# A change to a kernel

A Trainium2 kernel in raw Bass. Each change is traced through the code before it is run; then its result is given, and at the end why.

## The inputs

From the reference program:

~~~python
D_MODEL = 1024
BATCH = 1
SEQ = 256
DEPTH = 2
D_FF = 2816
DN_HEADS = 4
DN_HEAD_DIM = 128
DN_KEY_DIM = DN_HEADS * DN_HEAD_DIM
DN_VAL_DIM = DN_HEADS * DN_HEAD_DIM
DN_CONV = 4
DN_CHUNK = 64
CV_CHANNELS = 512
CV_KERNEL = 31
MLA_HEADS = 4
MLA_Q_LORA = 384
MLA_KV_LORA = 256
MLA_NOPE = 128
MLA_ROPE = 64
MLA_V = 128
ATTN_BLOCK = 128
ROPE_THETA = 10000.0
N_BRANCHES = 3
DEEPNORM_ALPHA = (2 * DEPTH) ** 0.25
DEEPNORM_BETA = (8 * DEPTH) ** -0.25
NORM_EPS = 1e-5
IN_SIZES = (DN_KEY_DIM, DN_KEY_DIM, DN_VAL_DIM, DN_VAL_DIM, DN_HEADS, DN_HEADS,
            2 * CV_CHANNELS, MLA_Q_LORA, MLA_KV_LORA, MLA_ROPE, N_BRANCHES * D_MODEL)
D_IN = sum(IN_SIZES)
N_MIXERS = 2
CONV_WIDTH = 3
ATTN_GROUPS = ((128, 1), (512, 4), (2048, 16))
N_GROUPS = len(ATTN_GROUPS)
HEADS_PER_GROUP = 5
HEAD_DIM = 64
ATTN_WIDTH = N_GROUPS * HEADS_PER_GROUP * HEAD_DIM
N_EXPERTS = 8
TOP_K = 2
D_FF_EXPERT = 2816
RMS_EPS = 1e-6
N_EVEN = (DEPTH + 1) // 2
N_ODD = DEPTH // 2
def setup_inputs(seed=0):
    out = dict(first_inputs(seed))
    for name, value in second_inputs(seed + 1).items():
        if name != "x":
            out[name + "_2"] = value
    return out
def setup_inputs(seed=0):
    import zlib
    import numpy as np
    out = dict(_drawn_inputs(seed))
    spreads = {}
    factors = {'b_gate': 8.0,
     'dn_a_log': 2.888,
     'dn_norm_w': 18.223,
     'cv_glu_b': 7.794,
     'cv_dw_b': 6.033,
     'cv_ln_g': 8.0,
     'cv_ln_b': 8.0,
     'cv_b_pw2': 4.579,
     'mla_q_norm_w': 8.0,
     'mla_kv_norm_w': 8.0}
    for name, (base, spread) in spreads.items():
        noise = np.random.default_rng([zlib.crc32(name.encode()), seed]).standard_normal(out[name].shape)
        drawn = base * np.exp(spread * noise) if base else spread * noise
        out[name] = jnp.asarray(drawn.astype(out[name].dtype))
    for name, factor in factors.items():
        out[name] = (out[name] * factor).astype(out[name].dtype)
    return out
~~~

## The kernel

This version passes the check below. Parts that the changes do not touch are left out, as marked.

~~~python
from contextlib import ExitStack
import numpy as np
import concourse.bass as bass
from concourse import mybir
F32 = mybir.dt.float32
F32R = mybir.dt.float32r
I32 = mybir.dt.int32
ALU = mybir.AluOpType
ACT = mybir.ActivationFunctionType
AX = mybir.AxisListType
P = 128
SEQ, D, DEPTH = 256, 1024, 2
TT = SEQ // P
KD = D // P
# ... lines 15 to 53 left out
    + [("z", [("w_in", 0, D, C_Z, 520)]),
       ("lora", [("w_in", 0, D, C_CQ, PANEL)]),
       ("lora", [("w_in", 0, D, C_CQ + PANEL, C_GATE - C_CQ - PANEL)])]
    + [("gate", [("w_in", 0, D, C_GATE + PANEL * i, PANEL)]) for i in range(GATE_PANELS)]
    + [("cv_out", [("cv_w_pw2", 0, CV, 0, D)]),
       ("dn_out", [("dn_w_o", 0, HEADS * HD, 0, D)]),
       ("mla_up", [("mla_w_uq", 0, QL, 0, HEADS * (NOPE + ROPE)), ("mla_w_ukv", 0, KVL, 0, HEADS * (NOPE + VD))]),
       ("mla_out", [("mla_w_o", 0, HEADS * VD, 0, D)]),
       ("out", [("w_out", 0, D // 2, 0, D)]),
       ("out", [("w_out", D // 2, D // 2, 0, D)])])
SECOND_PANELS = (
    [("conv_in", [("conv_w_in_2", 0, D, PANEL * i, PANEL)]) for i in range(6)]
    + [("conv_out", [("conv_w_out_2", 0, D // 2, 0, D)]), ("conv_out", [("conv_w_out_2", D // 2, D // 2, 0, D)])]
    + [("qk", [("attn_w_qkv_2", 0, D, PANEL * i, min(PANEL, 2 * AW - PANEL * i))]) for i in range(4)]
    + [("v", [("attn_w_qkv_2", 0, D, 2 * AW + 480 * i, 480)]) for i in range(2)]
    + [("attn_out", [("attn_w_o_2", 0, PANEL, 0, D)]),
       ("attn_out", [("attn_w_o_2", PANEL, 384, 0, D), ("attn_w_o_2", 896, 64, 0, D)])])
assert len(MIXER_PANELS) == MIX_USES
E_WIDTH, E_STEPS = 512, 6
E_LOADS = 3 * E_STEPS
E_START = (512, 0, 1024, 1536, 2048, 2560)
E_WORDS = KD * E_WIDTH
# ... lines 76 to 89 stand in the diff
PANEL_WORDS = max(sum(-(-rows // P) * cols for _, rows, cols in [(m, r, c) for m, _, r, _, c in pieces])
                  for _, pieces in MIXER_PANELS + SECOND_PANELS)
def landed(use):
    return 16 * sum(len(MIXER_PANELS[u][1]) for u in range(use % 2, use + 1, 2))
LANDED_LAYER = [landed(MIX_USES - 2), landed(MIX_USES - 1)]
def landed_second(use):
    return DEPTH * LANDED_LAYER[use % 2] + 16 * sum(len(SECOND_PANELS[u][1]) for u in range(use % 2, use + 1, 2))
E_IN = [16 * E_AT] * 3 + [16 * 2 * DEPTH * MOD_UNITS] + [landed_second(len(SECOND_PANELS) - 2), landed_second(len(SECOND_PANELS) - 1)]
assert len(SECOND_PANELS) % 2 == 0
def build(nc, a, out):
    with ExitStack() as ctx:
        def sb(name, shape, dt=F32):
            return ctx.enter_context(nc.sbuf_tensor(name, shape, dt))
        def sem(name):
            return ctx.enter_context(nc.semaphore(name))
        def v3(tile, at, *dims):
            n = int(np.prod(dims))
            piece = tile[:, at:at + n]
            if len(dims) == 1:
                return piece
            names = "abcd"[:len(dims)]
            return piece.rearrange(f"p ({' '.join(names)}) -> p {' '.join(names)}", **dict(zip(names, dims)))
# ... lines 112 to 158 left out
        def parts(at, step, *dims):
            return [v3(ffn_arena, at + j * step, *dims) for j in range(2)]
# ... lines 161 to 163 left out
        slot_x_parts, slot_unit_parts = parts(18432, 1024, KD, P), parts(20480, 512, E_WIDTH // P, P)
# ... lines 165 to 167 left out
        def expert_tile(name, rest=False):
            dims = expert_shape(name)
            if name == "d5":
                return v3(mod_rest if rest else mod_sum, 1024, *dims)
            at = E_WORDS // 2 if name == "u5" else E_SLOT[name] * E_WORDS
# ... lines 173 to 281 left out
        gate_in, up_in, down_in, mod_in = sem("gate_in"), sem("up_in"), sem("down_in"), sem("mod_in")
        gate_done, up_done, down_done = sem("gate_done"), sem("up_done"), sem("down_done")
        gate_high, up_high, down_high = sem("gate_high"), sem("up_high"), sem("down_high")
# ... lines 285 to 290 left out
        panel_used = sem("panel_used")
# ... lines 292 to 332 left out
        expert_used, expert_hi, expert_lo = gate_done, gate_high, gate_low
        out_ready, stored = sem("out_ready"), sem("stored")
        def expert_done(i, name, before=False):
            return i * E_LOADS + load_number(name) + 1 - (E_LOADS if before else 0)
        block = ctx.enter_context(nc.Block())
        @block.sync
        def _(sp):
# ... lines 340 to 423 left out
            with sp.Fori(0, DEPTH) as l:
# ... lines 425 to 431 left out
                for use, (_, pieces) in enumerate(MIXER_PANELS):
# ... lines 433 to 437 left out
            for use, (name, pieces) in enumerate(SECOND_PANELS):
                panel_load(pieces, DEPTH * MIX_USES + use, use % 2)
                if name == "conv_out" and use == 7:
                    ffn_loads(by_k(a["ffn_w_gate_2"][0]), by_k(a["ffn_w_up_2"][0]), by_k(a["ffn_w_down_2"][0]), DEPTH * FFN_LAYER)
            first = [a[name][0, 0:1].rearrange("o (k p) n -> p (o k) n", p=P) for name in ("moe_w_gate_2", "moe_w_up_2")]
            c = slice(E_START[0], E_START[0] + E_WIDTH)
            sp.wait_ge(panel_used, 2 + DEPTH * MIX_USES + len(SECOND_PANELS))
            sp.dma_start(expert_tile("g0"), first[0][:, :, c]).then_inc(expert_in[E_SLOT["g0"]], 16)
            sp.wait_ge(grow_done, 4)
            sp.dma_start(expert_tile("u0"), first[1][:, :, c]).then_inc(expert_in[E_SLOT["u0"]], 16)
            sp.wait_ge(plan_ready, 1)
            last_item = sp.value_load(plan[0:1, ITEMS:ITEMS + 1], min_val=3, max_val=ITEMS - 2)
            def expert(i):
                e = sp.value_load(plan[0:1, i:i + 1] if isinstance(i, int) else plan[0:1, bass.ds(i, 1)], min_val=0, max_val=NE - 1)
                return [a[name][0, bass.ds(e, 1)].rearrange("o (k p) n -> p (o k) n", p=P)
                        for name in ("moe_w_gate_2", "moe_w_up_2", "moe_w_down_2")]
            def expert_fetch(i, name, sources):
                s = int(name[1])
                sp.wait_ge(expert_used, E_BASE + expert_done(i, E_AFTER[name], E_ORDER.index(E_AFTER[name]) >= E_ORDER.index(name)))
                source = sources["gud".index(name[0])]
                c = slice(E_START[s], E_START[s] + expert_cols(s))
                src = source[:, c.start // P:c.stop // P, :] if name[0] == "d" else source[:, :, c]
# ... lines 460 to 472 stand in the diff
            for t in range(TT):
                sp.wait_ge(out_ready, t + 1)
                sp.dma_start(out[0, t * P:(t + 1) * P, :], H[:, t, :]).then_inc(stored, 16)
            sp.wait_ge(stored, 16 * TT)
        @block.gpsimd
        def _(pool):
            def keep(tile, op, pattern, base, step, fill):
                pool.drain()
                nc.gpsimd.affine_select(out=tile, in_=tile, pattern=pattern, compare_op=op, fill=fill, base=base,
                                        channel_multiplier=step)
            nc.gpsimd.memset(ident[:], 0.0)
            keep(ident[:], ALU.not_equal, [[-1, P]], 0, 1, 1.0)
            pool.drain().then_inc(const_ready, 1)
            for tile, value in ((ones, 1.0), (causal, 0.0), (prefix, 1.0), (strict, 1.0), (same, 1.0), (in_chunk, 0.0), (level, 1.0)):
                nc.gpsimd.memset(tile[:], value)
            nc.gpsimd.memset(glu_pad[:, :, 0:32], 0.0)
            for j in range(HALF):
                nc.gpsimd.memset(small[:, 160 + j:161 + j], float(np.float32(10000.0) ** np.float32(-j / HALF)))
            keep(causal[:], ALU.is_ge, [[-1, P]], 0, 1, MASKED)
            keep(prefix[:], ALU.is_ge, [[1, P]], 0, -1, 0.0)
            keep(strict[:], ALU.is_ge, [[-1, P]], -1, 1, 0.0)
# ... lines 494 to 541 left out
        def ffn_in(bank, weights):
            for f in range(FB):
                for k in range(KD):
                    last = split_mm(banks[:, bank, f * SEQ:(f + 1) * SEQ], [w[:, k, f * P:(f + 1) * P] for w in weights],
# ... lines 546 to 572 left out
        def ffn_down(pe, n, s, first=False, final=False, units=unit_parts, weights=down_parts, width=SEQ):
            pe.wait_ge(down_low, n + s + 2)
            pe.wait_ge(act_ready, n + s + 1)
            for f in range(FB):
                for t in range(width // P):
                    last = down_block(units, weights, f, t, first and f == 0, final and f == FB - 1)
            last.then_inc(down_done, 1)
        def ffn_pe(pe, n, f):
            pe.wait_ge(x_low, f * 2 + 2)
            ffn_gate(pe, n, 0)
            ffn_up(pe, n, 0)
            ffn_gate(pe, n, 1)
            ffn_up(pe, n, 1)
            ffn_down(pe, n, 0, first=True)
            with pe.Fori(2, NS - 1) as s:
                ffn_gate(pe, n, s)
                ffn_up(pe, n, s)
                ffn_down(pe, n, s - 1)
            ffn_gate(pe, n, NS - 1)
            ffn_up(pe, n, NS - 1)
            ffn_down_last(pe, n)
        def gather_pe(pe, i):
            pe.wait_ge(pick_ready, i + 1)
            for b in range(KD):
                for t in range(TT):
# ... lines 598 to 622 stand in the diff
            blocks = expert_cols(s) // P
            for c in range(2):
                for f in range(blocks):
                    last = split_mm(banks[:, c, :], [u[:, f, :] for u in slot_unit_parts], [v[:, f, c * 512:(c + 1) * 512] for v in w],
# ... lines 627 to 633 stand in the diff
            pe.wait_ge(weigh_ready, i + 1)
            pe.wait_ge(sum_done, i * 2 + 2)
            for t in range(TT):
                last = turn(banks[:, 2, t * P:(t + 1) * P], weigh[:, t, :])
            last.then_inc(weigh_turned, 1)
            expert_turn_pe(pe, 0, at)
            expert_up_pe(pe, i, 1, at + 2)
            expert_down_pe(pe, i, 0, at)
            for s in range(2, E_STEPS):
# ... lines 643 to 656 stand in the diff
                pe.wait_ge(x_ready, i + 2)
            for t in range(TT):
# ... lines 659 to 666 stand in the diff
        def mod_pe(pe, m, blocks=range(24)):
            pe.wait_ge(mod_summed, m + 1)
            for b in blocks:
                last = mm(banks[:, 0, b:b + 1], mod_sum[:, b * P:(b + 1) * P], ones[:, 0:1], start=True, stop=True)
            if blocks[-1] == 23:
                last.then_inc(mod_col_done, 1)
        def turn_h(pe, done, mod=None, fill=0):
            for t in range(TT):
                if t == 1 and mod is not None:
                    mod_pe(pe, mod, range(16))
                elif t == 1 and fill:
                    spin(5, fill)
                pe.wait_ge(norm_done, done + t + 1)
                for half in range(2):
                    for j in range(4):
                        b = 4 * half + j
                        last = turn(banks[:, (6, 4)[t] + half, j * P:(j + 1) * P], H[:, t, b * P:(b + 1) * P])
                    last.then_inc(turned, 1)
            if mod is not None:
                mod_pe(pe, mod, range(16, 24))
        act_fn = nc.scalar.activation
        def panel_high(act, n, s, landed_, done, tile, weights, high):
            act.wait_ge(landed_, (n + s) * 16 + 16)
            act.wait_ge(done, n + s + 1)
            for half in halves(tile):
                act_fn(weights[0][:, half, :], tile[:, half, :], ACT.Copy).then_inc(high, 1)
        def halves(tile):
            k = tile.shape[1] // 2
            return slice(0, k), slice(k, 2 * k)
        def gate_act(act, n, s):
            panel_high(act, n, s, gate_in, gate_done, gate_w, gate_parts, gate_high)
        def up_act(act, n, s):
            panel_high(act, n, s, up_in, up_done, up_w, up_parts, up_high)
        def down_act(act, n, s):
            panel_high(act, n, s, down_in, down_done, down_w, down_parts, down_high)
        def turned_tile(t):
            bank = (6, 4)[t]
            return banks[:, bank:bank + 2, :].rearrange("p h (j c) -> p (h j) c", j=4)
        def turned_act(act, before):
            for t in range(TT):
# ... lines 707 to 713 stand in the diff
            act.wait_ge(gate_done, n + s + 2)
            act.wait_ge(unit_ready, n + s + 1)
            act_fn(ffn_tmp[:, 0:width], banks[:, 4, 0:width], ACT.Silu).then_inc(silu_done, 1)
        def ffn_act(act, n):
            def step(s, final=False):
                silu_act(act, n, s, FB * SEQ)
                if final:
                    panel_high(act, n, s, down_in, gate_done, down_w, last_down_parts, down_high)
                else:
                    gate_act(act, n, s + 1)
                    up_act(act, n, s + 1)
                    down_act(act, n, s)
                act.wait_ge(unit_ready, n + s + 2)
                act_fn((last_unit_parts if final else unit_parts)[0], act_t, ACT.Copy).then_inc(unit_high, 1)
            up_act(act, n, 0)
# ... lines 729 to 742 stand in the diff
            act_fn(ffn_tmp[:, 0:width], banks[:, 4, 0:width], ACT.Silu).then_inc(silu_done, 1)
        def expert_unit_act(act, s, step):
            blocks = expert_cols(s) // P
            act.wait_ge(turned, E_TURNED + step + 1 - E_AT)
            act_fn(slot_unit_parts[0][:, 0:blocks, :], banks[:, 3, 0:blocks * P].rearrange("p (f c) -> p f c", f=blocks),
                   ACT.Copy).then_inc(unit_high, 1)
        def expert_act(act, i, weigh_act, gathered_act, slots_act, last=False):
            at = E_AT + i * E_STEPS
            expert_high_act(act, i, "u1")
            expert_high_act(act, i, "d0")
            weigh_act(i)
            for s in range(1, E_STEPS - 1):
                expert_silu_act(act, i, s, at + s, expert_cols(s))
                expert_unit_act(act, s - 1, at + s - 1)
                expert_high_act(act, i, f"g{s + 1}")
# ... lines 758 to 776 stand in the diff
        def std_act(act, m, eps):
            for t in range(TT):
                act.wait_ge(var_ready, m * TT - TT + t + 1)
                act_fn(spread[:, t, 0:1], moments[:, t, 1:2], ACT.Sqrt, bias=eps).then_inc(std_ready, 1)
        def ht_act(act, before):
            for i in range(4):
                t, half = i // 2, i % 2
                act.wait_ge(turned, before + i + 1)
                act_fn(HT[:, 4 * half:4 * half + 4, t * P:(t + 1) * P],
                       banks[:, (6, 4)[t] + half, :].rearrange("p (b c) -> p b c", b=4), ACT.Copy).then_inc(ht_ready, 1)
        tt, ts, stt = nc.vector.tensor_tensor, nc.vector.tensor_scalar, nc.vector.scalar_tensor_tensor
        def wide(ap, *dims):
            if len(dims) == 2:
                return ap.rearrange("p (a o) -> p a o", o=1).to_broadcast([P, *dims])
            return ap.rearrange("p (a b o) -> p a b o", b=dims[1], o=1).to_broadcast([P, *dims])
        def mod_vec(dve, m, j, cols):
            dve.wait_ge(mod_in, (m * MOD_UNITS + j) * 16 + 16)
            ts(mod_sum[:, cols], mod_w[:, 0, :], misc_col[:, 0:1], None, ALU.mult)
            for k in range(1, KD):
                dve.drain()
                stt(mod_sum[:, cols], mod_w[:, k, :], misc_col[:, k:k + 1], mod_sum[:, cols], ALU.mult, ALU.add)
            dve.drain().then_inc(mod_used, 1)
        def panel_low(dve, n, s, high, tile, weights, low):
            for i, half in enumerate(halves(tile)):
                dve.wait_ge(high, (n + s) * 2 + i + 1)
# ... lines 802 to 809 left out
        def x_low_vec(dve, f, x=x_parts, width=SEQ):
            for i, half in enumerate(halves(HT)):
# ... lines 812 to 822 left out
        def ffn_vec(dve, n, m=None):
            def step(s, final=False):
                if not final:
                    gate_vec(dve, n, s + 1)
                if m is not None and not final:
                    mod_vec(dve, m, s + 1, bass.ds(s * MOD_COLS + MOD_COLS, MOD_COLS))
                elif m is not None:
                    mod_vec(dve, m, NS, slice(NS * MOD_COLS, 3 * D))
                    dve.drain().then_inc(mod_summed, 1)
                dve.drain()
                if final:
                    panel_low(dve, n, s, down_high, down_w, last_down_parts, down_low)
                unit_vec(dve, n, s, FB * SEQ)
                if not final:
                    up_vec(dve, n, s + 1)
                    down_vec(dve, n, s)
                units = last_unit_parts if final else unit_parts
                dve.wait_ge(unit_high, n + s + 1)
                tt(units[1], act_t, units[0].bitcast(F32), ALU.subtract).then_inc(act_ready, 1)
            up_vec(dve, n, 0)
            if m is not None:
                mod_vec(dve, m, 0, slice(0, MOD_COLS))
# ... lines 845 to 856 stand in the diff
            tt(ffn_tmp[:, E_WIDTH:E_WIDTH + width], ffn_tmp[:, 0:width], banks[:, 5, 0:width], ALU.mult).then_inc(unit_ready, 1)
        def expert_rest_vec(dve, s, step):
            blocks = expert_cols(s) // P
            dve.wait_ge(unit_high, step + 1)
            tt(slot_unit_parts[1][:, 0:blocks, :], banks[:, 3, 0:blocks * P].rearrange("p (f c) -> p f c", f=blocks),
               slot_unit_parts[0][:, 0:blocks, :].bitcast(F32), ALU.subtract).then_inc(act_ready, 1)
        def expert_vec(dve, i, last=False):
            at = E_AT + i * E_STEPS
            expert_low_vec(dve, i, "u1")
            expert_low_vec(dve, i, "d0")
            for s in range(1, E_STEPS - 1):
                expert_rest_vec(dve, s - 1, at + s - 1)
                expert_low_vec(dve, i, f"g{s + 1}")
                expert_unit_vec(dve, i, s, at + s, expert_cols(s))
                expert_low_vec(dve, i, f"u{s + 1}")
# ... lines 872 to 882 stand in the diff
                expert_low_vec(dve, i + 1, "g1")
                expert_unit_vec(dve, i, 0, at + E_STEPS, E_WIDTH)
        def layer_norm(dve, m, scale, whole):
            for t in range(TT):
                if t == 0:
                    dve.wait_ge(tile_done, m)
                else:
                    dve.wait_ge(*whole)
                stt(H[:, t, :], H[:, t, :], scale, acc[:, t, :], ALU.mult, ALU.add)
                dve.drain()
                for half in range(2):
                    nc.vector.bn_stats(stats[:, t, half, :], H[:, t, half * 512:(half + 1) * 512])
                dve.drain()
                nc.vector.bn_aggr(moments[:, t, :], stats[:, t, :, :])
                dve.drain().then_inc(var_ready, 1)
                dve.wait_ge(norm_in, m * 32)
                stt(H[:, t, :], H[:, t, :], moments[:, t, 0:1], row_g[:], ALU.subtract, ALU.mult)
                dve.wait_ge(std_ready, m * TT - TT + t + 1)
                nc.vector.reciprocal(spread[:, t, 1:2], spread[:, t, 0:1])
                dve.drain()
                stt(H[:, t, :], H[:, t, :], spread[:, t, 1:2], row_b[:], ALU.mult, ALU.add).then_inc(norm_done, 1)
        def mixer_pe(pe, l):
# ... lines 905 to 911 left out
            def project(tile, c, bank, half):
                for k in range(KD):
                    last = mm(bank[:, half * SEQ:(half + 1) * SEQ], tile[:, k, c:c + P], HT[:, k, :], start=k == 0, stop=k == KD - 1)
                return last
            def projection(use, first_pair):
                tile = v3(panel_ready(use), 0, KD, PANEL)
                for j in range(2):
                    bank = pair_bank(first_pair + j)
                    for half in range(2):
                        last = project(tile, (2 * j + half) * P, bank, half)
# ... lines 922 to 1100 left out
            for b in range(QB + KVB):
                bank = (0, 0, 1, 2, 2)[b]
                at = (0, SEQ, 0, 0, SEQ)[b]
                for t in range(TT):
                    last = turn(banks[:, bank, at + t * P:at + (t + 1) * P], lora[:, t, b * P:(b + 1) * P])
# ... lines 1106 to 1182 left out
        def mixer_act(act, l):
            def copy(out, src):
                return act_fn(out, src, ACT.Copy)
# ... lines 1186 to 1306 left out
            for b in range(QB + KVB):
                bank, at = (0, 0, 1, 2, 2)[b], (0, SEQ, 0, 0, SEQ)[b]
                dst = cqT[:, b, :] if b < QB else ckvT[:, b - QB, :]
                last = act_fn(dst, banks[:, bank, at:at + SEQ], ACT.Identity, scale=pcol[:, ROW_QN + b:ROW_QN + b + 1], bias=0.0)
# ... lines 1311 to 1323 left out
            for h in range(HEADS):
                for i, tile in enumerate((first_s, second_s)):
# ... lines 1326 to 1587 left out
        def _(pe):
# ... lines 1589 to 1721 left out
                                  start=k == 0, stop=k == KD - 1)
                if t == 0:
                    last.then_inc(tile_done, 1)
            pe.drain().then_inc(mix_done, 1)
            pe.drain().then_inc(panel_used, 2)
            norm_pe(3)
            for t in range(TT):
                for k in range(KD):
                    last = mm(banks[:, 6, t * NE:(t + 1) * NE], HT[:, k, t * P:(t + 1) * P], router[:, k, :], start=k == 0, stop=k == KD - 1)
            last.then_inc(route_done, 1)
            spin(5, 3)
            pe.wait_ge(chosen_ready, 1)
            for t in range(TT):
                mm(banks[:, 7, t * NE:(t + 1) * NE], prefix[:], chosen[:, t, :], start=True, stop=t == 0)
                if t:
                    mm(banks[:, 7, t * NE:(t + 1) * NE], ones[:], chosen[:, 0, :], start=False, stop=True)
            for t in range(TT):
                mm(banks[:, 7, 16:16 + NE], ones[:], chosen[:, t, :], start=t == 0, stop=t == TT - 1)
            mm(banks[:, 6, 0:P], ones[:], prefix[:], start=True, stop=True).then_inc(counted, 1)
            spin(5, 10)
            pe.wait_ge(plan_ready, 1)
            last_item = pe.value_load(plan[0:1, ITEMS:ITEMS + 1], min_val=3, max_val=ITEMS - 2)
# ... lines 1744 to 1750 stand in the diff
        @block.scalar
        def _(act):
            act.drain().then_inc(silu_done, 1)
            act.wait_ge(setup_turned, 1)
            act_fn(mod_bias[:], banks[:, 3, 0:P], ACT.Copy)
            act_fn(misc_col[:, 0:8], banks[:, 3, P:P + 8], ACT.Silu)
            act_fn(misc_col[:, 8:32], banks[:, 3, P + 8:P + 32], ACT.Copy)
            act_fn(small[:, 320:324], banks[:, 3, 160:164], ACT.Copy).then_inc(col_ready, 1)
            with act.Fori(0, DEPTH) as l:
                n = l * FFN_LAYER
                gate_act(act, n, 0)
                turned_act(act, l * 12)
                ffn_act(act, n)
                std_act(act, l * LN_LAYER + 1, 4 * LN_EPS)
                ht_act(act, l * 12 + 4)
                mod_act(act, l * 2)
                mixer_act(act, l)
                std_act(act, l * LN_LAYER + 2, LN_EPS)
                gate_act(act, n + NS, 0)
                turned_act(act, l * 12 + 8)
                ffn_act(act, n + NS)
                std_act(act, l * LN_LAYER + 3, 4 * LN_EPS)
# ... lines 1773 to 1779 left out
            def norm_act(j, high=False):
                rms_act(j)
                for q in range(4):
# ... lines 1783 to 1788 left out
                    if high and q % 2:
                        half = halves(HT)[q // 2]
                        act.drain()
                        act_fn(x_parts[0][:, half, :], HT[:, half, :], ACT.Copy).then_inc(x_high, 1)
                act.wait_ge(grow_done, j + 1)
                for i in range(2):
                    last = act_fn(gate_row[:, i * 512:(i + 1) * 512], banks[:, i, :], ACT.Copy)
                last.then_inc(grow_ready, 1)
            norm_act(0)
            for i in range(8):
                act.wait_ge(pair_done, PAIRS + i + 1)
                dst = b_conv if i < 4 else c_conv
                act_fn(dst[:, 2 * (i % 4):2 * (i % 4) + 2, :], banks[:, 4 + i % 4, :].rearrange("p (a b) -> p a b", a=2), ACT.Copy).then_inc(pair_taken, 1)
# ... lines 1802 to 1806 left out
            for i in range(12):
# ... lines 1808 to 1811 left out
                act_fn(dst, banks[:, 4 + i % 4, 0:cols], ACT.Copy).then_inc(pair_taken, 1)
            def blocks_act(dst, bank, q):
                if q < 3:
                    return act_fn(dst[:, 2 * q:2 * q + 2, :], banks[:, bank, :].rearrange("p (a b) -> p a b", a=2), ACT.Copy)
                act_fn(dst[:, 6, :], banks[:, bank, 0:SEQ], ACT.Copy)
                return act_fn(dst[0:AW % P, 7, :], banks[0:AW % P, bank, SEQ:], ACT.Copy)
            for q in range(8):
                act.wait_ge(a_turned, q + 1)
                blocks_act(a_qT if q < 4 else a_kT, q, q % 4).then_inc(a_qk_ready, 1)
            act.wait_ge(a_max, 1)
            act_fn(a_up, a_up, ACT.Exp)
            for h in range(AH):
                for t in range(TT):
                    i = t * AH + h
                    s = a_s[:, h, 0:P] if t == 0 else a_s[:, h, P:]
                    act_fn(s, s, ACT.Exp, scale=A_SCALE, bias=a_neg[:, i:i + 1], accum_out=a_sum[:, i:i + 1])
                act.drain().then_inc(a_exp, 1)
            for q in range(4):
                act.wait_ge(a_oT_done, q + 1)
                blocks_act(a_oT, 4 + q, q).then_inc(a_oT_ready, 1)
            norm_act(3)
            act.wait_ge(route_exp, 1)
            act_fn(r_exp, r_exp, ACT.Exp).then_inc(route_exp, 1)
            def gathered_act(i):
                act.wait_ge(gathered, i + 1)
                for b in range(KD):
# ... lines 1838 to 1844 stand in the diff
                act.wait_ge(expert_used, E_BASE + expert_done(i, "d5"))
                act_fn(slot_out[:, 512:D], banks[:, 1, :], ACT.Copy).then_inc(slots_taken, 1)
            def weigh_act(i):
# ... lines 1848 to 1857 stand in the diff
                expert_act(act, i, weigh_act, gathered_act, slots_act)
            expert_act(act, last_item, weigh_act, gathered_act, slots_act, True)
            rms_act(4)
        @block.vector
        def _(dve):
            for s in (gate_low, up_low, down_low, unit_ready, mod_used):
                dve.drain().then_inc(s, 1)
            dve.wait_ge(setup_in, 16)
            dve.drain().then_inc(norm_done, TT)
            dve.wait_ge(setup_row, 112)
            nc.vector.tensor_copy(small[0:2 * TT, 192:192 + P], small[0:2 * TT, 0:P].bitcast(I32)).then_inc(pos_ready, 1)
            dve.wait_ge(const_ready, 1)
            dve.wait_ge(col_ready, 1)
            with dve.Fori(0, DEPTH) as l:
                n = l * FFN_LAYER
                gate_vec(dve, n, 0)
                turned_vec(dve, l * 2)
                ffn_vec(dve, n, l * 2)
                layer_norm(dve, l * LN_LAYER + 1, 2 * ALPHA, (down_done, n + NS + 1))
                mixer_vec(dve, l)
                layer_norm(dve, l * LN_LAYER + 2, ALPHA, (mix_done, l + 1))
# ... lines 1879 to 1994 left out
            for t in range(TT):
                for i, heads in enumerate((8, AH - 8)):
# ... lines 1997 to 2029 left out
            expert_low_vec(dve, -1, "g0")
# ... lines 2031 to 2074 left out
            dve.drain().then_inc(plan_ready, 1)
            ts(item_expert, item_expert, 1.0, None, ALU.add)
            dve.drain()
            tt(item_hot, by_item(item_expert), by_expert(count_up[:, 0:NE]), ALU.is_equal)
            dve.drain()
            pick_expert(item_pass, first_item)
            tt(item_pass, count_up[:, 0:ITEMS], item_pass, ALU.subtract)
            dve.drain()
            ts(item_pass, item_pass, -1.0, -float(P), ALU.add, ALU.mult)
            for t in range(TT):
                pick_expert(item_slot[:, t, :], token_rank[:, t, :])
                tt(item_slot[:, t, :], item_slot[:, t, :], item_pass, ALU.add)
                pick_expert(item_gate[:, t, :], route[:, t * NE:(t + 1) * NE])
            def weigh_vec(i):
                for t in range(TT):
                    last = ts(weigh[:, t, :], count_up, mod_sum[:, bass.ds(256 + t * ITEMS + i, 1)], mod_sum[:, bass.ds(288 + t * ITEMS + i, 1)],
                              ALU.is_equal, ALU.mult)
                last.then_inc(weigh_ready, 1)
            def pick_vec(i):
                for t in range(TT):
                    last = ts(pick[:, t, :], count_up, mod_sum[:, bass.ds(256 + t * ITEMS + i, 1)], None, ALU.is_equal)
                last.then_inc(pick_ready, 1)
# ... lines 2097 to 2103 stand in the diff
            expert_low_vec(dve, 0, "g1")
            expert_unit_vec(dve, -1, 0, E_AT, E_WIDTH)
            def sum_vec(i):
                for t in range(TT):
                    dve.wait_ge(scattered, i * 2 + t + 1)
                    b = (2, 6)[t]
                    tt(experts_sum[:, t, :], experts_sum[:, t, :], banks[:, b:b + 2, :].rearrange("p b c -> p (b c)"), ALU.add).then_inc(sum_done, 1)
            with dve.Fori(0, last_item) as i:
                expert_vec(dve, i)
                sum_vec(i)
                weigh_vec(i + 1)
                pick_vec(i + 2)
                dve.drain()
            expert_vec(dve, last_item, True)
            sum_vec(last_item)
            dve.drain()
            residual(3, experts_sum)
            dve.wait_ge(norm_in, NORMS * 32 + 16)
            for t in range(TT):
                dve.wait_ge(std_ready, (NORMS + 4) * TT + t + 1)
                nc.vector.reciprocal(spread[:, t, 1:2], spread[:, t, 0:1])
                dve.drain()
# ... lines 2126 to 2147 left out
~~~

## The check

Each version is built for the chip and then run in the instruction-level simulator with its race detector on. The run must end, and the outputs must be finite and agree with the reference within bounds. A version can fail by a data race, a semaphore race, a deadlock, NaN or inf, wrong values, a read of memory that it has not written, or a refusal by the build. The simulator fills memory that was never written with NaN and refuses most reads of bytes that still belong to an earlier tile.

## Change 1, to the kernel above

~~~diff
--- before.py
+++ after.py
@@ -76,14 +76,14 @@
 E_AT = (2 * DEPTH + 1) * NS
 E_BASE = E_AT + 1
 E_TURNED = 4 * (DEPTH * 3 + 4)
-E_ORDER = ["g1", "u1", "d0", "g2", "u2", "d1", "g3", "u3", "d2", "g4", "u4", "d3", "g5", "u5", "d4", "d5", "g0", "u0"]
+E_ORDER = ["g1", "u1", "d0", "g2", "u2", "d1", "g3", "u3", "d2", "g4", "u4", "d3", "g5", "u5", "d4", "g0", "d5", "u0"]
 E_SLOT = dict(g1=0, u1=1, d0=2, g2=3, u2=0, d1=1, g3=2, u3=3, d2=0, g4=1, u4=2, d3=3, g5=0, u5=4, d4=1, d5=5, g0=2, u0=3)
 E_AFTER = dict(g1="u5", u1="d4", d0="g0", g2="u0", u2="g1", d1="u1", g3="d0", u3="g2", d2="u2", g4="d1", u4="g3", d3="u3",
                g5="d2", u5="d2", d4="g4", d5="d5", g0="u4", u0="d3")
 def expert_cols(s):
     return min(E_WIDTH, FF - s * E_WIDTH)
 def load_number(name):
-    return 2 + E_ORDER.index(name)
+    return 3 + E_ORDER.index(name)
 def slot_loads(name):
     own = [m for m in E_ORDER if E_SLOT[m] == E_SLOT[name]]
     return len(own), own.index(name)
@@ -460,13 +460,14 @@
                 sp.dma_start(expert_tile(name), src).then_inc(expert_in[E_SLOT[name]], 16)
             with sp.Fori(0, last_item) as i:
                 sources = expert(i)
-                for name in E_ORDER[:16]:
+                for name in E_ORDER[:15]:
                     expert_fetch(i, name, sources)
-                sources = expert(i + 1)
-                for name in E_ORDER[16:]:
-                    expert_fetch(i, name, sources)
+                following = expert(i + 1)
+                expert_fetch(i, "g0", following)
+                expert_fetch(i, "d5", sources)
+                expert_fetch(i, "u0", following)
             sources = expert(last_item)
-            for name in E_ORDER[:16]:
+            for name in E_ORDER[:15] + ["d5"]:
                 expert_fetch(last_item, name, sources)
             sp.wait_ge(norm_done, (DEPTH * LN_LAYER + 1) * TT)
             sp.dma_start(row_b[:], row(a["final_g_2"].rearrange("(o d) -> o d", o=1))).then_inc(norm_in, 16)
@@ -598,25 +599,25 @@
                     last = mm(banks[:, 6 + b // 4, (b % 4) * P:(b % 4 + 1) * P], x_norm[:, t, b * P:(b + 1) * P], pick[:, t, :],
                               start=t == 0, stop=t == TT - 1)
             last.then_inc(gathered, 1)
-        def expert_in_pe(pe, i, name, bank, before=False):
-            pe.wait_ge(expert_lo, E_BASE + expert_done(i, name, before))
+        def expert_in_pe(pe, i, name, bank, loads=1):
+            pe.wait_ge(expert_lo, E_BASE + expert_done(i, name))
             w = expert_parts(name)
             cols = expert_cols(int(name[1]))
             for k in range(KD):
                 last = split_mm(banks[:, bank, 0:cols], [v[:, k, :] for v in slot_x_parts], [v[:, k, :] for v in w], k == 0, k == KD - 1)
-            last.then_inc(expert_used, 1)
+            last.then_inc(expert_used, loads)
         def expert_gate_pe(pe, i, s, step):
             pe.wait_ge(silu_done, step)
             expert_in_pe(pe, i, f"g{s}", 4)
-        def expert_up_pe(pe, i, s, step):
+        def expert_up_pe(pe, i, s, step, loads=1):
             pe.wait_ge(unit_ready, step)
-            expert_in_pe(pe, i, f"u{s}", 5)
+            expert_in_pe(pe, i, f"u{s}", 5, loads)
         def expert_turn_pe(pe, s, step):
             pe.wait_ge(unit_ready, step + 2)
             for f in range(expert_cols(s) // P):
                 last = turn(banks[:, 3, f * P:(f + 1) * P], ffn_tmp[:, E_WIDTH + f * P:E_WIDTH + (f + 1) * P])
             last.then_inc(turned, 1)
-        def expert_down_pe(pe, i, s, step):
+        def expert_down_pe(pe, i, s, step, loads=1):
             pe.wait_ge(expert_lo, E_BASE + expert_done(i, f"d{s}"))
             pe.wait_ge(act_ready, step + 1)
             w = expert_parts(f"d{s}")
@@ -627,7 +628,7 @@
                                     s == 0 and f == 0, s == E_STEPS - 1 and f == blocks - 1)
                 if s == E_STEPS - 1 and c == 0:
                     last.then_inc(down_done, 1)
-            last.then_inc(expert_used, 1)
+            last.then_inc(expert_used, loads)
         def expert_pe(pe, i, final=False):
             at = E_AT + i * E_STEPS
             expert_gate_pe(pe, i, 1, at + 2)
@@ -643,14 +644,16 @@
                 expert_gate_pe(pe, i, s, at + s + 1)
                 expert_turn_pe(pe, s - 1, at + s - 1)
                 expert_up_pe(pe, i, s, at + s + 1)
-                if s == E_STEPS - 1 and not final:
+                if s == E_STEPS - 2 and not final:
                     gather_pe(pe, i + 1)
                 expert_down_pe(pe, i, s - 1, at + s - 1)
             expert_turn_pe(pe, E_STEPS - 1, at + E_STEPS - 1)
-            expert_down_pe(pe, i, E_STEPS - 1, at + E_STEPS - 1)
             if not final:
                 pe.wait_ge(x_low, (i + 1 + FFNS) * 2 + 2)
                 expert_gate_pe(pe, i, 0, at + E_STEPS + 1)
+            expert_down_pe(pe, i, E_STEPS - 1, at + E_STEPS - 1, 2 if final else 1)
+            if not final:
+                expert_up_pe(pe, i, 0, at + E_STEPS + 1)
             pe.wait_ge(slots_taken, i + 1)
             pe.wait_ge(weigh_taken, i + 1)
             if not final:
@@ -659,8 +662,6 @@
                 for c in range(2):
                     last = mm(banks[:, (2, 6)[t] + c, :], weighT[:, t, :], slot_out[:, c * 512:(c + 1) * 512], start=True, stop=True)
                 last.then_inc(scattered, 1)
-            if not final:
-                expert_up_pe(pe, i, 0, at + E_STEPS + 1)
         def spin(bank, n):
             for _ in range(n):
                 mm(banks[:, bank, :], ident[:], level[:, 0:4, :].rearrange("p i c -> p (i c)"), start=True, stop=True)
@@ -707,7 +708,6 @@
                 act.wait_ge(turned, before + 2 * t + 2)
                 act_fn(x_parts[0][:, :, t * P:(t + 1) * P], turned_tile(t), ACT.Copy).then_inc(x_high, 1)
         def x_high_act(act, x=x_parts, width=SEQ):
-            act.drain()
             for half in halves(HT):
                 act_fn(x[0][:, half, :], HT[:, half, 0:width], ACT.Copy).then_inc(x_high, 1)
         def silu_act(act, n, s, width):
@@ -729,14 +729,14 @@
             with act.Fori(0, NS - 1) as s:
                 step(s)
             step(NS - 1, True)
-        def expert_high_act(act, i, name):
+        def expert_high_act(act, i, name, skipped=0):
             loads, own = slot_loads(name)
             extra = 1 if E_SLOT[name] in (E_SLOT["g0"], E_SLOT["u0"]) else 0
             act.wait_ge(expert_in[E_SLOT[name]], E_IN[E_SLOT[name]] + (i * loads + own + extra) * 16 + 16)
             act.wait_ge(expert_used, E_BASE + expert_done(i, name) - 3)
             tile, high = expert_tile(name), expert_high(name)
-            for half in halves(tile):
-                act_fn(high[:, half, :], tile[:, half, :], ACT.Copy).then_inc(expert_hi, 1)
+            for h, half in enumerate(halves(tile)):
+                act_fn(high[:, half, :], tile[:, half, :], ACT.Copy).then_inc(expert_hi, 1 if h else 1 + skipped)
         def expert_silu_act(act, i, s, step, width):
             act.wait_ge(expert_used, E_BASE + expert_done(i, f"g{s}"))
             act.wait_ge(unit_ready, step + 1)
@@ -758,19 +758,22 @@
                 expert_high_act(act, i, f"u{s + 1}")
                 expert_high_act(act, i, f"d{s}")
             final = E_STEPS - 1
+            if not last:
+                gathered_act(i + 1)
             expert_silu_act(act, i, final, at + final, expert_cols(final))
             expert_unit_act(act, final - 1, at + final - 1)
-            expert_high_act(act, i, f"d{final}")
             if not last:
                 expert_high_act(act, i, "g0")
-                gathered_act(i + 1)
+                act.wait_ge(expert_used, E_BASE + expert_done(i, f"u{final}"))
+                x_high_act(act, slot_x_parts, P)
+            expert_high_act(act, i, f"d{final}", 2 if last else 0)
             expert_unit_act(act, final, at + final)
             if not last:
                 expert_high_act(act, i, "u0")
+                expert_silu_act(act, i, 0, at + E_STEPS, E_WIDTH)
             slots_act(i)
             if not last:
                 expert_high_act(act, i + 1, "g1")
-                expert_silu_act(act, i, 0, at + E_STEPS, E_WIDTH)
         def mod_act(act, m):
             act.wait_ge(mod_col_done, m + 1)
             act_fn(mod_col[:, bass.ds(m * 24, 24)], banks[:, 0, 0:24], ACT.Copy)
@@ -845,12 +848,12 @@
             with dve.Fori(0, NS - 1) as s:
                 step(s)
             step(NS - 1, True)
-        def expert_low_vec(dve, i, name):
+        def expert_low_vec(dve, i, name, loads=1):
             tile, rest, high = expert_tile(name), expert_tile(name, True), expert_high(name)
             for h, half in enumerate(halves(tile)):
                 dve.wait_ge(expert_hi, (E_AT + expert_done(i, name)) * 2 - 1 + h)
                 last = tt(rest[:, half, :], tile[:, half, :], high[:, half, :].bitcast(F32), ALU.subtract)
-            last.then_inc(expert_lo, 1)
+            last.then_inc(expert_lo, loads)
         def expert_unit_vec(dve, i, s, step, width):
             dve.wait_ge(silu_done, step + 2)
             dve.wait_ge(expert_used, E_BASE + expert_done(i, f"u{s}"))
@@ -872,11 +875,12 @@
                 expert_low_vec(dve, i, f"d{s}")
             final = E_STEPS - 1
             expert_rest_vec(dve, final - 1, at + final - 1)
-            expert_low_vec(dve, i, f"d{final}")
+            if not last:
+                expert_low_vec(dve, i, "g0")
             expert_unit_vec(dve, i, final, at + final, expert_cols(final))
             if not last:
-                expert_low_vec(dve, i, "g0")
                 x_low_vec(dve, i + FFNS + 1, slot_x_parts, P)
+            expert_low_vec(dve, i, f"d{final}", 2 if last else 1)
             expert_rest_vec(dve, final, at + final)
             if not last:
                 expert_low_vec(dve, i, "u0")
@@ -1744,7 +1748,7 @@
             gather_pe(pe, 0)
             pe.wait_ge(x_low, FFNS * 2 + 2)
             expert_gate_pe(pe, -1, 0, E_AT + 1)
-            expert_up_pe(pe, -1, 0, E_AT + 1)
+            expert_up_pe(pe, -1, 0, E_AT + 1, 2)
             with pe.Fori(0, last_item) as i:
                 expert_pe(pe, i)
             expert_pe(pe, last_item, True)
@@ -1838,7 +1842,7 @@
                     last = act_fn(HT[:, b, 0:P], banks[:, 6 + b // 4, (b % 4) * P:(b % 4 + 1) * P], ACT.Identity,
                                   scale=mod_scale[:, b:b + 1], bias=mod_col[:, 72 + b:73 + b])
                 last.then_inc(x_ready, 1)
-                x_high_act(act, slot_x_parts, P)
+                act.drain()
             def slots_act(i):
                 act.wait_ge(down_done, i + FFNS * NS + 2)
                 act_fn(slot_out[:, 0:512], banks[:, 0, :], ACT.Copy)
@@ -1848,10 +1852,11 @@
                 act.wait_ge(weigh_turned, i + 1)
                 act_fn(weighT.rearrange("p t c -> p (t c)"), banks[:, 2, 0:SEQ], ACT.Copy).then_inc(weigh_taken, 1)
             expert_high_act(act, -1, "g0")
-            expert_high_act(act, -1, "u0")
+            expert_high_act(act, -1, "u0", 2)
             act.wait_ge(plan_ready, 1)
             last_item = act.value_load(plan[0:1, ITEMS:ITEMS + 1], min_val=3, max_val=ITEMS - 2)
             gathered_act(0)
+            x_high_act(act, slot_x_parts, P)
             expert_high_act(act, 0, "g1")
             expert_silu_act(act, -1, 0, E_AT, E_WIDTH)
             with act.Fori(0, last_item) as i:
@@ -2097,7 +2102,7 @@
             dve.drain().then_inc(sum_done, 2)
             last_item = dve.value_load(plan[0:1, ITEMS:ITEMS + 1], min_val=3, max_val=ITEMS - 2)
             pick_vec(0)
-            expert_low_vec(dve, -1, "u0")
+            expert_low_vec(dve, -1, "u0", 2)
             x_low_vec(dve, FFNS, slot_x_parts, P)
             weigh_vec(0)
             pick_vec(1)
~~~

### Trace

1. Hunks, in order.
 - `E_ORDER`: g0 moves before d5. `load_number` goes from 2+ to 3+.
 - SP: fetches g0, d5, u0 in that order, with two expert values live. The last item fetches d5 alone.
 - PE: `loads` parameters on `expert_used`. `gather_pe(i+1)` moves to s=4 (banks 6, 7). g0 goes before d5, and u0 after d5, ahead of the scatter.
 - `x_high_act` loses its drain. `gathered_act` ends with a drain instead of `x_high_act`.
 - ACT: `skipped` on `expert_hi`. `gathered_act` comes earlier, `x_high_act` follows a wait on u5, and silu 0 precedes `slots_act`.
 - DVE: low g0, unit 5, `x_low_vec`, low d5, rest 5. `loads` on `expert_lo`.
 - Prologue: u0 counts 2 (PE, DVE) or `skipped=2` (ACT).

2. Numbering. `expert_done(i, name)` is now 18i + index + 4. For i=-1 this gives g0 = 1, (d5 = 2), u0 = 3. PE and DVE count 1 and then 2 for u0, reaching 3. For i=0, g1 is 4, u1 is 5 and d0 is 6. Inside an item PE uses g1, u1, d0, g2, ..., g5, u5, d4, g0, d5, u0, which is exactly `E_ORDER`. In the last item d4 reaches 18i+18, and d5 with 2 reaches 18i+20, its own number. The counts match.

3. Does `expert_hi` match? DVE waits for `(E_AT + expert_done(i, name)) * 2 - 1 + h`. g0 at -1 gives 2·E_AT+1 and +2. For u0 it asks +5 and +6. ACT's `1 if h else 1 + skipped` adds 3 on the first half (2+3=5) and then 1. For the last d5: 36+3=39 and 40 relative to 18i, as asked. No half is released early.

4. High buffers. ACT waits for `expert_done(i, name) - 3`, so each load reuses what the load three before it left. For g0: g5 used; d5: u5; u0: d4; next g1: g0. At i=0, u1 waits for 2, met by the jump to 3 when u0 is used, and d0 waits for 3. `expert_high` is left out; a period of three in the load number fits, since 18 divides by 3. What lies under the buffer u0 takes in the prologue is not printed.

5. DMA reuse. Slot 2 runs d0, g3, u4, g0; slot 3 runs g2, u3, d3, u0; `slot_loads` orders do not change. `d0="g0"` with index 15 ≥ 2 refers to the previous item: at i=0 it is E_BASE+1, the prologue g0. `g2="u0"` is E_BASE+3. d5 at i=0 now asks E_BASE+2, which only the prologue u0 satisfies; that needs no fetch behind d5, so it resolves. u5 sits in the second half of slot 0, and g1 waits for u5. `expert_in` at -1 for g0: (-4+3+1)·16+16 = 16, so the load thresholds agree.

6. Early gather. Are banks 6 and 7 free at s=4? Their last reader is `sum_vec(i-1)`, and PE waits `sum_done, i * 2 + 2` at the start of item i. `pick` for i+1 comes from the end of iteration i-1; `pick_vec(i+2)` follows `scattered`, which PE issues after the gather. The scatter into bank 6 waits `x_ready, i + 2`, incremented after ACT's reads of both banks. That also orders the one-bank rule in the Trainium skill's "PSUM — Partial Sum Buffer".

7. HT and `slot_x_parts`. ACT writes HT in `gathered_act(i+1)` while PE still multiplies item i: does this harm `slot_x_parts`? They are separate from HT, and `x_high_act` waits for `expert_done(i, f"u{final}")`, the last reader of item i's x. DVE's `x_low_vec` follows `x_high`. HT's earlier DVE reader finished before PE's g0 passed `x_low`, which precedes the next gather. The removed drain is replaced by `act.drain()` at the end of `gathered_act`, so ACT's write-then-read of HT remains ordered, in the prologue also. The default-argument form of `x_high_act` has no printed caller; other callers cannot be seen.

8. Do the engines wait in a ring? ACT's d4 high waits for d3 used. PE does gather before d3 and needs only `pick_ready` there. Then:
 - ACT: gathered, silu 5 (g5), unit 4 (turn 4), high g0, wait u5, x high, high d5, unit 5, high u0, silu 0, slots.
 - DVE: rest 4, low g0, unit 5 (silu 5, u5), x low, low d5, rest 5, low u0, low g1, unit 0.
 - PE: g5, turn 4, u5, d4, turn 5, g0, d5, u0, slots wait, scatter.
 Turn 5 needs DVE's unit 5, which needs only high g0 ahead of it. g0 needs `x_low`. d5 needs rest 5, which follows ACT's unit 5 after turn 5. u0 needs low u0, needing d4 used. ACT's g1 high follows slots, which needs d5. Every wait points backward.

9. PSUM and scratch. g0 writes bank 4 after `silu_done` at+7 (silu 5). u0 writes bank 5 after `unit_ready` at+7 (unit 5). Silu 0 overwrites `ffn_tmp[:, 0:512]` after waiting `unit_ready, step + 1` = at+7, when unit 5 has read it. Unit 0 overwrites the upper half after u0 used, later in PE order than turn 5; PE matmuls complete in order per the Trainium skill's "TensorE: Matmul & The Clock Gate". The scatter into bank 3 follows d5, which waited for rest 5, the last reader. Banks 0 and 1 are read by `slots_act` while PE works on bank 1 then 5, and `slots_taken` guards the next d0.

10. Last item. ACT skips gather and g0, and d5 high waits for 18i+17, u5's number. SP fetches d5 after the previous d5. DVE's low with 2 yields 18i+20, and `slots_act` waits for the same. No dangling wait appears.

11. Increments of 2 and 3 on compute instructions. The Trainium skill's overview says compute semaphores go by 1. The passing code uses 2 on drains only, so engine instructions with 2 or 3 stay a residual build or semaphore risk, though nothing printed refuses a larger amount.

12. Weighing. Each count, buffer and order closes. The riskiest access is ACT's `x_high_act` into `slot_x_parts` for the next item, closed by `act.wait_ge(expert_used, E_BASE + expert_done(i, f"u{final}"))`. Residual doubt lies in the hidden `expert_high` layout and the larger increments. The forecast is a pass.

Verdict before the run: it passes the check (chance of passing: 80 in 100).

### Result

The version passed the check. It also gave the right result on a Trainium2 chip.

## Why change 1 passed

A near version failed with a data race:

~~~text
RaceCondition: Single-core race (core 0)
READ(expert_raw_51) without proper synchronization with prior op WRITE(expert_raw_51) that updates down_in to 896, but this READ only waited on down_in >= 880. The prior op is SDMA packets on HWDGE queue of SP (qSPDynamicHW) engines 0,1,2,3,4,5,6,7,8,9,10,11,12,13,14,15 (#318 on engine 0).
Prior Instruction I-560 :  SP DMACopy wait:S[panel_used]>=58 out=[dt.float32@expert_raw_51_set+8192:[[16384, 128], [512, 8], [1, 512]]] in=[dt.float32@in_moe_w_gate_2_dram_set+512:[[2816, 128], [360448, 8], [1, 512]]] queue=qSPDynamicHW mode=Copy oob_is_err=True cce_op=AluOpType.bypass single_packet=False ant_dge_precooked=True  update:S[down_in]+=16
[cut]
~~~

From that version to this one (the hunks that bear on the fault; 2 others are left out):

~~~diff
--- before.py
+++ after.py
@@ -84,5 +84,5 @@
     return min(E_WIDTH, FF - s * E_WIDTH)
 def load_number(name):
-    return 2 + E_ORDER.index(name)
+    return 3 + E_ORDER.index(name)
 def slot_loads(name):
     own = [m for m in E_ORDER if E_SLOT[m] == E_SLOT[name]]
@@ -600,17 +600,17 @@
                               start=t == 0, stop=t == TT - 1)
             last.then_inc(gathered, 1)
-        def expert_in_pe(pe, i, name, bank, before=False):
-            pe.wait_ge(expert_lo, E_BASE + expert_done(i, name, before))
+        def expert_in_pe(pe, i, name, bank, loads=1):
+            pe.wait_ge(expert_lo, E_BASE + expert_done(i, name))
             w = expert_parts(name)
             cols = expert_cols(int(name[1]))
             for k in range(KD):
                 last = split_mm(banks[:, bank, 0:cols], [v[:, k, :] for v in slot_x_parts], [v[:, k, :] for v in w], k == 0, k == KD - 1)
-            last.then_inc(expert_used, 1)
+            last.then_inc(expert_used, loads)
         def expert_gate_pe(pe, i, s, step):
             pe.wait_ge(silu_done, step)
             expert_in_pe(pe, i, f"g{s}", 4)
-        def expert_up_pe(pe, i, s, step):
+        def expert_up_pe(pe, i, s, step, loads=1):
             pe.wait_ge(unit_ready, step)
-            expert_in_pe(pe, i, f"u{s}", 5)
+            expert_in_pe(pe, i, f"u{s}", 5, loads)
         def expert_turn_pe(pe, s, step):
             pe.wait_ge(unit_ready, step + 2)
@@ -1750,5 +1749,5 @@
             pe.wait_ge(x_low, FFNS * 2 + 2)
             expert_gate_pe(pe, -1, 0, E_AT + 1)
-            expert_up_pe(pe, -1, 0, E_AT + 1)
+            expert_up_pe(pe, -1, 0, E_AT + 1, 2)
             with pe.Fori(0, last_item) as i:
                 expert_pe(pe, i)
@@ -1853,5 +1853,5 @@
                 act_fn(weighT.rearrange("p t c -> p (t c)"), banks[:, 2, 0:SEQ], ACT.Copy).then_inc(weigh_taken, 1)
             expert_high_act(act, -1, "g0")
-            expert_high_act(act, -1, "u0")
+            expert_high_act(act, -1, "u0", 2)
             act.wait_ge(plan_ready, 1)
             last_item = act.value_load(plan[0:1, ITEMS:ITEMS + 1], min_val=3, max_val=ITEMS - 2)
@@ -2103,5 +2103,5 @@
             last_item = dve.value_load(plan[0:1, ITEMS:ITEMS + 1], min_val=3, max_val=ITEMS - 2)
             pick_vec(0)
-            expert_low_vec(dve, -1, "u0")
+            expert_low_vec(dve, -1, "u0", 2)
             x_low_vec(dve, FFNS, slot_x_parts, P)
             weigh_vec(0)
~~~

The fragile place is the prologue g0. Moving g0 from index 16 to 15 in `E_ORDER` lowers its number by one.

With `return 2 + E_ORDER.index(name)`, `expert_done(-1, "g0")` is 0. DVE's low pass then waits `(E_AT + expert_done(i, name)) * 2 - 1 + h` = 2·E_AT-1 and 2·E_AT. The earlier feed-forward panels already reach those counts, so DVE need not wait for ACT's g0 copies.

The message fits. I-560 is the g0 prologue load, raising `down_in` to 896, while the read had waited only for 880. ACT's own wait, `E_IN[...] + (i * loads + own + extra) * 16 + 16`, asks 896, so the unprinted reader is likely DVE's subtraction.

With `return 3 + E_ORDER.index(name)`, g0 is 1. DVE asks 2·E_AT+1 and +2, which only ACT's g0 halves supply, after 896. u0 becomes 3, and the d5 between them, at 2, has no prologue load. Its place is counted by `expert_up_pe(..., 2)`, `expert_high_act(act, -1, "u0", 2)` and `expert_low_vec(dve, -1, "u0", 2)`.

The rule comes from the message and the code: a semaphore wait that orders a read of what a DMA or another engine wrote must be for a count that cannot be reached without the full increment of its own producer, or of work ordered after that producer's completion.

The trace in hindsight. Steps 2 and 3 decided it: g0 = 1 and u0 = 3, with the `expert_hi` values matching, is what the near version lacks.

Two statements are false. Step 3, "39 and 40 relative to 18i": `expert_hi` counts two per load, so the base is 2·E_AT + 36i. Step 8, "needs only high g0 ahead of it": `expert_rest_vec(dve, final - 1, at + final - 1)` also stands ahead of unit 5 and waits on `unit_high`; the order still has no ring.

Step 11's doubt is settled: increments of 2 and 3 on compute instructions passed the check, and the chip run was right. Steps 4 and 7 rest partly on left-out lines, the `expert_high` layout and the `x_low_vec` body.

To carry over. When a reordering moves a load that a prologue also issues, recompute the prologue's semaphore thresholds, and check that each one that waits for the prologue's own data exceeds what earlier phases have already counted and that skipped places are counted on every engine.
